# Re-pacing the expert-lookup turns of one chunk through the mixing work of the next, with new turn points on TensorE, ScalarE and VectorE

A Trainium2 kernel in raw Bass, reviewed for correctness before it was run.

## The reference

~~~python
import jax, jax.numpy as jnp
from jax import lax
import numpy as np
D_MODEL = 1024
BATCH = 1
SEQ = 1024
DEPTH = 1
D_MIX = D_MODEL
RET_HEADS = 4
RET_QK_DIM = 64
RET_V_DIM = 128
RET_QK = RET_HEADS * RET_QK_DIM
RET_WIDTH = RET_HEADS * RET_V_DIM
GDN_HEADS = 4
GDN_HEAD_DIM = 128
GDN_WIDTH = GDN_HEADS * GDN_HEAD_DIM
CONV_K = 4
CONV_CH = 3 * GDN_WIDTH
CHUNK = 128
ROPE_BASE = 10000.0
NORM_EPS = 1e-6
PEER_HEADS = 8
PEER_KEYS = 128
PEER_EXPERTS = PEER_KEYS * PEER_KEYS
PEER_QDIM = 256
PEER_HALF = PEER_QDIM // 2
PEER_TOPK = 16
PEER_BLOCK = 128
SPLITS = (RET_QK, RET_QK, RET_WIDTH, RET_WIDTH, GDN_WIDTH, GDN_WIDTH, GDN_WIDTH, GDN_WIDTH, GDN_HEADS, GDN_HEADS)
IN_COLS = sum(SPLITS)
kernel_name = 'hybrid_retention_gdn_peer'
def _rmsnorm(x, w):
    xf = x.astype(jnp.float32)
    y = xf * lax.rsqrt(jnp.mean(xf * xf, axis=-1, keepdims=True) + NORM_EPS)
    return (y * w.astype(jnp.float32)).astype(x.dtype)
def _heads(t, n_heads):
    b, t_len, _ = t.shape
    return t.reshape(b, t_len, n_heads, -1).transpose(0, 2, 1, 3)
def _rope(t):
    t_len, d = t.shape[-2], t.shape[-1]
    half = d // 2
    inv = ROPE_BASE ** (-jnp.arange(half, dtype=jnp.float32) / half)
    ang = jnp.arange(t_len, dtype=jnp.float32)[:, None] * inv[None, :]
    cos, sin = jnp.cos(ang), jnp.sin(ang)
    t1, t2 = t[..., :half], t[..., half:]
    return jnp.concatenate([t1 * cos - t2 * sin, t1 * sin + t2 * cos], axis=-1)
def _retention(q, k, v):
    b, h, t_len, dk = q.shape
    n = t_len // CHUNK
    lg = jnp.log1p(-jnp.exp2(-5.0 - jnp.arange(h, dtype=jnp.float32)))
    k = k * (dk ** -0.5)
    q = q.reshape(b, h, n, CHUNK, dk)
    k = k.reshape(b, h, n, CHUNK, dk)
    v = v.reshape(b, h, n, CHUNK, -1)
    idx = jnp.arange(CHUNK, dtype=jnp.float32)
    diff = idx[:, None] - idx[None, :]
    decay = jnp.where(diff >= 0, jnp.exp(lg[:, None, None] * jnp.maximum(diff, 0.0)), 0.0)
    scores = jnp.einsum('bhnid,bhnjd->bhnij', q, k) * decay[None, :, None]
    intra = jnp.einsum('bhnij,bhnje->bhnie', scores, v)
    k_dec = k * jnp.exp(lg[:, None] * (CHUNK - 1.0 - idx))[None, :, None, :, None]
    chunk_kv = jnp.einsum('bhncd,bhnce->nbhde', k_dec, v)
    chunk_decay = jnp.exp(lg * CHUNK)[None, :, None, None]
    def step(state, kv):
        return state * chunk_decay + kv, state
    _, s_prev = lax.scan(step, jnp.zeros_like(chunk_kv[0]), chunk_kv)
    q_dec = q * jnp.exp(lg[:, None] * (idx + 1.0))[None, :, None, :, None]
    inter = jnp.einsum('bhncd,nbhde->bhnce', q_dec, s_prev)
    return (intra + inter).reshape(b, h, t_len, -1)
def _gated_delta_rule(q, k, v, g, beta):
    b, h, t_len, dk = q.shape
    dv = v.shape[-1]
    n = t_len // CHUNK
    q = (q * (dk ** -0.5)).reshape(b, h, n, CHUNK, dk)
    k = k.reshape(b, h, n, CHUNK, dk)
    v = v.reshape(b, h, n, CHUNK, dv)
    g = g.reshape(b, h, n, CHUNK)
    beta = beta.reshape(b, h, n, CHUNK)
    gc = jnp.cumsum(g, axis=-1)
    causal = jnp.tril(jnp.ones((CHUNK, CHUNK), dtype=bool))
    strict = jnp.tril(jnp.ones((CHUNK, CHUNK), dtype=bool), -1)
    gdiff = gc[..., :, None] - gc[..., None, :]
    lmask = jnp.where(causal, jnp.exp(jnp.where(causal, gdiff, 0.0)), 0.0)
    kb = k * beta[..., None]
    kkt = jnp.einsum('bhnid,bhnjd->bhnij', kb, k) * lmask
    m = jnp.eye(CHUNK, dtype=kkt.dtype) + jnp.where(strict, kkt, 0.0)
    rhs = jnp.concatenate([v * beta[..., None], kb * jnp.exp(gc)[..., None]], axis=-1)
    sol = lax.linalg.triangular_solve(m, rhs, left_side=True, lower=True, unit_diagonal=True)
    u, w = sol[..., :dv], sol[..., dv:]
    attn = jnp.einsum('bhnid,bhnjd->bhnij', q, k) * lmask
    q_dec = q * jnp.exp(gc)[..., None]
    glast = gc[..., -1:]
    k_st = k * jnp.exp(glast - gc)[..., None]
    dec = jnp.exp(glast[..., 0])
    xs = tuple(jnp.moveaxis(t, 2, 0) for t in (q_dec, attn, u, w, k_st, dec))
    def step(state, inp):
        qd, at, uc, wc, ks, dc = inp
        v_new = uc - jnp.einsum('bhcd,bhde->bhce', wc, state)
        o = jnp.einsum('bhcd,bhde->bhce', qd, state) + jnp.einsum('bhij,bhje->bhie', at, v_new)
        state = state * dc[..., None, None] + jnp.einsum('bhcd,bhce->bhde', ks, v_new)
        return state, o
    s0 = jnp.zeros((b, h, dk, dv), dtype=q.dtype)
    _, o = lax.scan(step, s0, xs)
    return jnp.moveaxis(o, 0, 2).reshape(b, h, t_len, dv)
def _causal_short_conv(x, w):
    ch = x.shape[-1]
    return lax.conv_general_dilated(x, w[:, None, :], window_strides=(1,), padding=[(CONV_K - 1, 0)],
                                    dimension_numbers=('NWC', 'WIO', 'NWC'), feature_group_count=ch)
def _peer(h, wq, sub_keys, u_tab, v_tab):
    b, t_len, d = h.shape
    hb = h.reshape(-1, PEER_BLOCK, d)
    def block(xb):
        q = (xb @ wq).reshape(PEER_BLOCK, PEER_HEADS, 2, PEER_HALF)
        s = jnp.einsum('thpd,hpkd->thpk', q, sub_keys).astype(jnp.float32)
        s1, i1 = lax.top_k(s[:, :, 0], PEER_TOPK)
        s2, i2 = lax.top_k(s[:, :, 1], PEER_TOPK)
        cand = (s1[..., :, None] + s2[..., None, :]).reshape(PEER_BLOCK, PEER_HEADS, -1)
        cid = (i1[..., :, None] * PEER_KEYS + i2[..., None, :]).reshape(PEER_BLOCK, PEER_HEADS, -1)
        best, pos = lax.top_k(cand, PEER_TOPK)
        ids = jnp.take_along_axis(cid, pos, axis=-1).reshape(PEER_BLOCK, -1)
        gate = jax.nn.softmax(best, axis=-1).reshape(PEER_BLOCK, -1)
        act = jax.nn.gelu(jnp.einsum('tkd,td->tk', u_tab[ids], xb).astype(jnp.float32), approximate=False)
        return jnp.einsum('tk,tkd->td', (gate * act).astype(xb.dtype), v_tab[ids])
    return lax.map(block, hb).reshape(b, t_len, d)
def setup_inputs(seed: int = 0) -> dict:
    key = jax.random.key(seed)
    ks = jax.random.split(key, 16)
    f32 = jnp.float32
    def nrm(k, shape, scale):
        return jax.random.normal(k, shape, f32) * scale
    x = nrm(ks[0], (BATCH, SEQ, D_MODEL), 1.0)
    ln1_w = 1.0 + nrm(ks[1], (DEPTH, D_MODEL), 0.02)
    w_in = nrm(ks[2], (DEPTH, D_MODEL, IN_COLS), D_MODEL ** -0.5)
    ret_norm_w = 1.0 + nrm(ks[3], (DEPTH, RET_WIDTH), 0.02)
    conv_w = nrm(ks[4], (DEPTH, CONV_K, CONV_CH), CONV_K ** -0.5)
    A_log = jnp.log(jax.random.uniform(ks[5], (DEPTH, GDN_HEADS), f32, 1.0, 16.0))
    dt = jnp.exp(jax.random.uniform(ks[6], (DEPTH, GDN_HEADS), f32, np.log(1e-3), np.log(1e-1)))
    dt_bias = dt + jnp.log(-jnp.expm1(-dt))
    gdn_norm_w = 1.0 + nrm(ks[7], (DEPTH, GDN_HEAD_DIM), 0.02)
    w_out = nrm(ks[8], (DEPTH, D_MIX, D_MODEL), D_MIX ** -0.5)
    ln2_w = 1.0 + nrm(ks[9], (DEPTH, D_MODEL), 0.02)
    peer_wq = nrm(ks[10], (DEPTH, D_MODEL, PEER_HEADS * PEER_QDIM), D_MODEL ** -0.5)
    peer_keys = nrm(ks[11], (DEPTH, PEER_HEADS, 2, PEER_KEYS, PEER_HALF), PEER_HALF ** -0.5)
    peer_u = nrm(ks[12], (DEPTH, PEER_EXPERTS, D_MODEL), D_MODEL ** -0.5)
    peer_v = nrm(ks[13], (DEPTH, PEER_EXPERTS, D_MODEL), PEER_HEADS ** -0.5)
    lnf_w = 1.0 + nrm(ks[14], (D_MODEL,), 0.02)
    return {'x': x, 'ln1_w': ln1_w, 'w_in': w_in, 'ret_norm_w': ret_norm_w, 'conv_w': conv_w,
            'A_log': A_log, 'dt_bias': dt_bias, 'gdn_norm_w': gdn_norm_w, 'w_out': w_out,
            'ln2_w': ln2_w, 'peer_wq': peer_wq, 'peer_keys': peer_keys, 'peer_u': peer_u,
            'peer_v': peer_v, 'lnf_w': lnf_w}
def reference(x, ln1_w, w_in, ret_norm_w, conv_w, A_log, dt_bias, gdn_norm_w, w_out,
              ln2_w, peer_wq, peer_keys, peer_u, peer_v, lnf_w):
    f32 = jnp.float32
    offsets = [int(o) for o in np.cumsum(SPLITS)[:-1]]
    for l in range(DEPTH):
        h = _rmsnorm(x, ln1_w[l])
        proj = (h @ w_in[l]).astype(f32)
        rq, rk, rv, rg, gq, gk, gv, gz, ga, gb = jnp.split(proj, offsets, axis=-1)
        q_r = _rope(_heads(rq, RET_HEADS))
        k_r = _rope(_heads(rk, RET_HEADS))
        o_r = _retention(q_r, k_r, _heads(rv, RET_HEADS))
        mu = jnp.mean(o_r, axis=-1, keepdims=True)
        var = jnp.mean(jnp.square(o_r - mu), axis=-1, keepdims=True)
        o_r = ((o_r - mu) * lax.rsqrt(var + NORM_EPS)).transpose(0, 2, 1, 3).reshape(x.shape[0], x.shape[1], RET_WIDTH)
        y_r = o_r * ret_norm_w[l].astype(f32) * jax.nn.silu(rg)
        qkv = jax.nn.silu(_causal_short_conv(jnp.concatenate([gq, gk, gv], axis=-1), conv_w[l].astype(f32)))
        cq, ck, cv = jnp.split(qkv, 3, axis=-1)
        q_g = _heads(cq, GDN_HEADS)
        k_g = _heads(ck, GDN_HEADS)
        q_g = q_g * lax.rsqrt(jnp.sum(q_g * q_g, axis=-1, keepdims=True) + NORM_EPS)
        k_g = k_g * lax.rsqrt(jnp.sum(k_g * k_g, axis=-1, keepdims=True) + NORM_EPS)
        g_dec = -jnp.exp(A_log[l].astype(f32)) * jax.nn.softplus(ga + dt_bias[l].astype(f32))
        beta = jax.nn.sigmoid(gb)
        o_g = _gated_delta_rule(q_g, k_g, _heads(cv, GDN_HEADS),
                                g_dec.transpose(0, 2, 1), beta.transpose(0, 2, 1))
        o_g = _rmsnorm(o_g.transpose(0, 2, 1, 3), gdn_norm_w[l].astype(f32))
        y_g = o_g.reshape(x.shape[0], x.shape[1], GDN_WIDTH) * jax.nn.silu(gz)
        mixed = jnp.concatenate([y_r, y_g], axis=-1).astype(x.dtype)
        x = x + mixed @ w_out[l]
        h2 = _rmsnorm(x, ln2_w[l])
        x = x + _peer(h2, peer_wq[l], peer_keys[l], peer_u[l], peer_v[l])
    return _rmsnorm(x, lnf_w)
_drawn_inputs = setup_inputs
def setup_inputs(seed=0):
    import zlib
    import numpy as np
    out = dict(_drawn_inputs(seed))
    spreads = {}
    factors = {'ret_norm_w': 43.566, 'gdn_norm_w': 40.732, 'lnf_w': 23.71, 'ln2_w': 17.854}
    for name, (base, spread) in spreads.items():
        noise = np.random.default_rng([zlib.crc32(name.encode()), seed]).standard_normal(out[name].shape)
        drawn = base * np.exp(spread * noise) if base else spread * noise
        out[name] = __import__('jax').numpy.asarray(drawn.astype(out[name].dtype))
    for name, factor in factors.items():
        out[name] = (out[name] * factor).astype(out[name].dtype)
    return out
~~~

## The kernel before

This version passed the check below.

Parts that the change does not touch are left out, as marked.

~~~python
from contextlib import ExitStack
import concourse.bass as bass
import numpy as np
from concourse import mybir
ALU = mybir.AluOpType
ACT = mybir.ActivationFunctionType
AX = mybir.AxisListType.X
F32 = mybir.dt.float32
U32 = mybir.dt.uint32
P = 128
D = 1024
KT = D // P
SEQ = 1024
NCH = SEQ // P
H = 4
DV = 128
EPS = 1e-6
WB = 256
IN_BLOCKS, OUT_BLOCKS, Q_BLOCKS = 14, 4, 8
BLOCKS = IN_BLOCKS + OUT_BLOCKS + Q_BLOCKS
PH, TOPK, KEYS = 8, 16, 128
SLOTS = PH * TOPK
QUARTER = 4
TURNS = SLOTS // QUARTER
LAG = 6
RING = 8
LEVELS = 7
LOWEST = -3.0e38
COUNT0 = 64
LATE = 2
TAB = 1 + 1 + 1 + 1 + LEVELS + H
USES = (
    [("hT", 2, 0), ("hT", 2, 1), ("qk_in", 1, 0), ("vr_in", 1, 0), ("gR_in", 1, 0), ("conv_in", 3, 0),
     ("conv_in", 3, 1), ("conv_in", 3, 2), ("gG_in", 1, 0), ("ab_in", 1, 0), ("retT", 1, 0), ("ret_s", 1, 0),
     ("ret_norm", 1, 0), ("ret_state", 1, 0), ("gc_in", 1, 0), ("E", 1, 0), ("kbT", 1, 0),
     ("norm_in", 2, 0), ("norm_in", 2, 1), ("kst", 1, 0), ("vb", 1, 0), ("NT", 1, 0), ("attn", 1, 0)]
    + [(e, LEVELS, i) for i in range(LEVELS) for e in ("inv_P", "inv_T", "inv_TT")]
    + [("wT", 1, 0), ("vnew", 1, 0), ("gdn_norm", 1, 0), ("gdn_state", 1, 0), ("mT", 2, 0), ("mT", 2, 1),
       ("x2", 2, 0), ("x2", 2, 1), ("h2T", 2, 0), ("h2T", 2, 1)]
    + [("qT", 4, i) for i in range(4)] + [("scores", 4, i) for i in range(4)]
)
BANKS = 6
PACE = [1] * 60
NUSE = -(-len(USES) // BANKS) * BANKS
def build(nc, x, w, w_ab, keysT, u_tab, v_tab, cols, rows, head_rows, tables, rope, qdec, small, out):
    with ExitStack() as ctx:
        def sb(name, shape, dt=F32):
            return ctx.enter_context(nc.sbuf_tensor(name, [P, *shape], dt))
        def sem(name):
            return ctx.enter_context(nc.semaphore(name))
        tab = sb("tab", [TAB, P])
        ident, causal, strict, ones = (tab[:, i, :] for i in range(4))
        level_mask = [tab[:, 4 + i, :] for i in range(LEVELS)]
        ret_decay = tab[:, 4 + LEVELS:4 + LEVELS + H, :]
        ropes = sb("ropes", [3, NCH, 32])
        ret_qdec = sb("ret_qdec", [H, P])
        smalls = sb("smalls", [10])
        lnT = sb("lnT", [KT])
        conv_w = sb("conv_w", [12, 4])
        rowsb = sb("rowsb", [2, D])
        ln2_row, lnf_row = rowsb[:, 0, :], rowsb[:, 1, :]
        headsb = sb("headsb", [5 * P + 2 * H])
        retw_row, gdnw_row = headsb[:, 0:512], headsb[:, 512:640]
        a_log, dt_bias = headsb[:, 640:644], headsb[:, 644:648]
        neg_a = sb("neg_a", [H])
        eps_col = sb("eps_col", [1])
        w_ab_sb = sb("w_ab_sb", [KT, 2 * H])
        keys_sb = sb("keys_sb", [16, P])
        wbuf = [sb(f"wbuf{i}", [KT, WB]) for i in range(2)]
        x_in = sb("x_in", [D])
        x2 = sb("x2_row", [D])
        rowbuf = sb("rowbuf", [D])
        actT = sb("actT", [KT, P])
        qk_r = sb("qk_r", [2 * H, 2, 32])
        v_r = sb("v_r", [H, DV])
        gate_r = sb("gate_r", [H, DV])
        gate_g = sb("gate_g", [H, DV])
        ab = sb("ab", [2, H])
        conv_in = sb("conv_in", [12, P + 3])
        area = sb("area", [10, 256])
        ret_rot = area[:, 0:2, :].rearrange("p a (h z d) -> p (a h) z d", z=2, d=32)
        ret_tmp = area[:, 2:4, :].rearrange("p a (h z d) -> p (a h) z d", z=2, d=32)
        retT = area[:, 4:6, :].rearrange("p a (b t) -> p (a b) t", t=P)
        ret_qz = area[:, 2:4, :].rearrange("p a (b t) -> p (a b) t", t=P)
        ret_qd = area[:, 0:2, :].rearrange("p a (b t) -> p (a b) t", t=P)
        ret_kd = area[:, 7, :].rearrange("p (h d) -> p h d", d=64)
        ret_s = area[:, 8:10, :].rearrange("p a (b t) -> p (a b) t", t=P)
        flat = area[:, :, :].rearrange("p a b -> p (a b)")
        conv = flat[:, 0:1536].rearrange("p (c t) -> p c t", t=P)
        norms = flat[:, 1536:2560].rearrange("p (c t) -> p c t", t=P)
        cmask = sb("decayT", [H, P])
        expg = sb("expg", [H, P])
        vb = sb("vb", [H, DV])
        kst = sb("kst", [H, P])
        vnew = sb("vnew", [H, DV])
        qdT = sb("qdT", [H, P])
        state_g = sb("state_g", [H, DV])
        state_r = sb("state_r", [2, DV])
        arena = sb("arena", [16, 256])
        half = lambda i: arena[:, 2 * i:2 * i + 2, :].rearrange("p a (b t) -> p (a b) t", t=P)
# ... lines 101 to 125 left out
        gelu = sb("gelu", [SLOTS])
        weight = sb("weight", [SLOTS])
        diag = sb("diag", [TOPK, P])
        y_sb = diag[:, 0:D // P, :].rearrange("p k t -> p (k t)")
        bank = [ctx.enter_context(nc.psum_tensor(f"bank{i}", [P, 512], F32)) for i in range(BANKS)]
        y_ps = [ctx.enter_context(nc.psum_tensor(f"y_ps{i}", [P, 512], F32)) for i in range(2)]
        per_chunk = {
# ... lines 133 to 136 left out
            "sqrt2": 1, "h2": 1, "gate_in": 1, "gate_exp": 1, "routed": 1,
            "peer_in": 1, "ids_late": 1, "gelu": PH, "weight": PH, "diag": SLOTS, "yss": 1, "yms": 1,
            "sqrt_y": 1, "y_out": 1, "pe_done": 1,
        }
        for e, m, _ in USES:
            per_chunk[e] = m
        S = {e: sem(e) for e in per_chunk}
# ... lines 144 to 150 left out
        v_loaded = [sem(f"v_loaded{i}") for i in range(RING)]
        u_used, v_used = sem("u_used"), sem("v_used")
        mix_chain, peer_chain = sem("mix_chain"), sem("peer_chain")
        N_CONST = 11
        def event(name, n, i=0):
            return S[name], n * per_chunk[name] + i + 1
        def event_before(name, n):
            return S[name], n * per_chunk[name]
        def used(sem_, n, s):
            return sem_, n * SLOTS + (s + 1 + COUNT0)
        def follows(eng, name, n):
            if not isinstance(n, int) or n > 0:
                eng.wait_ge(*event_before(name, n))
        block = ctx.enter_context(nc.Block())
        @block.sync
# ... lines 166 to 186 left out
        def _(pool):
# ... lines 188 to 194 left out
            with pool.Fori(0, NCH) as n:
                pool.wait_ge(*event("peer_in", n))
                pool.sem_inc(passed, 1)
                for t in range(TURNS + LAG):
                    for q in range(QUARTER):
# ... lines 200 to 203 left out
                        if s < SLOTS:
                            pool.wait_ge(*used(u_used, n, s - RING))
                            pool.sem_inc(passed, 1)
                            gather(u_tab, urow[s % RING][:, :], s, u_loaded[s % RING])
                        s -= QUARTER * LAG
                        if s >= 0:
                            pool.wait_ge(*used(v_used, n, s - RING))
                            pool.sem_inc(passed, 1)
                            gather(v_tab, vrow[s % RING][:, :], s, v_loaded[s % RING])
        @block.tensor
        def _(pe):
# ... lines 215 to 232 left out
            def mix(n, turn):
                use = [0]
                def take():
# ... lines 236 to 240 left out
                    elif not isinstance(n, int) or n > 0:
                        v += NUSE
                        while v >= len(USES):
                            v -= BANKS
                        pe.wait_ge(*event(USES[v][0], n - 1, USES[v][2]))
# ... lines 246 to 259 left out
                def project_rows(full_event=True):
# ... lines 261 to 268 left out
                    given(last)
                    pe.wait_ge(full, n * len(USES) + use[0])
                    pe.sem_inc(w_free, 1)
                def project_cols():
# ... lines 273 to 282 left out
                    given(last)
                    pe.wait_ge(full, n * len(USES) + use[0])
                    pe.sem_inc(w_free, 1)
                turn()
# ... lines 287 to 314 left out
                pe.wait_ge(*event("vr_in", n))
                follows(pe, "ret_state", n)
                if isinstance(n, int):
                    pe.wait_ge(start_up, 3)
# ... lines 319 to 366 left out
                        last = mm(b[:, P * h:P * h + P], TT[:, h, :], Pm[:, h, :], start=True, stop=True)
                    given(last)
                    b = take()
                    for h in range(H):
                        last = mm(b[:, P * h:P * h + P], Pm[:, h, :], TT[:, h, :], start=True, stop=True)
                    given(last)
                    turn()
                pe.wait_ge(*event("inv_TT", n, LEVELS - 1))
                pe.wait_ge(*event("kbe", n))
                b = take()
                for h in range(H):
                    last = mm(b[:, P * h:P * h + P], kbe[:, h, :], TT[:, h, :], start=True, stop=True)
                given(last)
                pe.wait_ge(*event("wT", n))
                follows(pe, "gdn_state", n)
                b = take()
                for h in range(H):
                    mm(b[:, P * h:P * h + P], TT[:, h, :], vb[:, h, :], start=True, stop=False)
                    last = mm(b[:, P * h:P * h + P], wT[:, h, :], state_g[:, h, :], start=False, stop=True)
                given(last)
                turn()
                pe.wait_ge(*event("vnew", n))
                pe.wait_ge(*event("qd", n))
                b = take()
                for h in range(H):
                    mm(b[:, P * h:P * h + P], qdT[:, h, :], state_g[:, h, :], start=True, stop=False)
                    last = mm(b[:, P * h:P * h + P], attnT[:, h, :], vnew[:, h, :], start=False, stop=True)
                given(last)
                b = take()
                for h in range(H):
                    last = mm(b[:, P * h:P * h + P], kst[:, h, :], vnew[:, h, :], start=True, stop=True)
                given(last)
                turn()
                pe.wait_ge(*event("mixed", n))
                pe.wait_ge(*event("ret_mixed", n))
                for j in range(2):
                    transposes(lambda i: rowbuf[:, P * (4 * j + i):P * (4 * j + i) + P], 4)
                turn()
                pe.wait_ge(*event("mT", n, 1))
                for j in range(2):
                    project_rows()
                    turn()
                pe.wait_ge(*event("h2", n))
                for j in range(2):
                    transposes(lambda i: rowbuf[:, P * (4 * j + i):P * (4 * j + i) + P], 4)
                turn()
                pe.wait_ge(*event("h2T", n, 1))
                for j in range(4):
                    project_cols()
                    turn()
                for j in range(4):
                    pe.wait_ge(*event("qT", n, j))
                    b = take()
                    for i in range(4):
                        last = mm(b[:, P * i:P * i + P], qT[:, 4 * j + i, :], keys_sb[:, 4 * j + i, :],
                                  start=True, stop=True)
                    given(last)
                assert use[0] == len(USES) and blk[0] == BLOCKS
            pe.sem_inc(w_free, 2)
            pe.sem_inc(v_used, COUNT0)
            chunks(pe, mix, peer_turn, lambda n: None)
        @block.scalar
        def _(act):
            act.wait_ge(const_in, 16 * N_CONST)
            act.wait_ge(start_up, 3)
            A = nc.scalar.activation
            A(neg_a[:, :], a_log, ACT.Exp).then_inc(start_up, 1)
            def peer_turn(n, t):
                if t % QUARTER == 0 and 0 < t <= TURNS:
                    h = t // QUARTER - 1
                    act.wait_ge(*used(u_used, n, TOPK * h + TOPK - 1))
                    A(gelu[:, TOPK * h:TOPK * h + TOPK], dots[:, TOPK * h:TOPK * h + TOPK], ACT.Gelu
                      ).then_inc(S["gelu"], 1)
                if t % QUARTER == 1 and 1 < t <= TURNS + 1:
                    h = t // QUARTER - 1
                    act.wait_ge(*event("weight", n, h))
                    for k in range(TOPK):
                        s = TOPK * h + k
                        act.wait_ge(*used(v_used, n, s - TOPK))
                        A(diag[:, k, :], ident, ACT.Copy, scale=weight[:, s:s + 1]).then_inc(S["diag"], 1)
            def finish(n):
                act.wait_ge(*used(v_used, n, SLOTS - 1))
                A(y_sb[:, 0:512], y_ps[0][:, :], ACT.Square, accum_out=st[:, 60:61])
                A(y_sb[:, 512:1024], y_ps[1][:, :], ACT.Square, accum_out=st[:, 61:62]).then_inc(S["yss"], 1)
                act.wait_ge(*event("yms", n))
                A(st[:, 59:60], st[:, 58:59], ACT.Sqrt).then_inc(S["sqrt_y"], 1)
                act.wait_ge(S["y_out"], n + 2)
                act.dma_start(out[at(n)].rearrange("o p d -> (o p) d"), y_sb[:, :]).then_inc(y_stored, 16)
                act.wait_ge(y_stored, n * 16 + 16)
            def mix(n, turn):
                use = [0]
                def given():
                    u = use[0]
                    use[0] += 1
                    act.wait_ge(full, n * len(USES) + u + 1)
                    return bank[u % BANKS]
                def skip(k):
                    use[0] += k
                def heads(ap):
                    return ap[:, :].rearrange("p (h t) -> p h t", t=P)
                turn()
                act.wait_ge(*event("rms1", n))
                A(st[:, 1:2], st[:, 0:1], ACT.Sqrt).then_inc(S["sqrt1"], 1)
                turn()
                skip(2)
                for name, dst, f in (("qk_in", qk_r[:, :, :, :].rearrange("p h z d -> p (h z d)"), ACT.Copy),
                                     ("vr_in", v_r[:, :, :].rearrange("p h d -> p (h d)"), ACT.Copy),
                                     ("gR_in", gate_r[:, :, :].rearrange("p h d -> p (h d)"), ACT.Silu)):
                    if name == "qk_in":
                        follows(act, "ret_qd", n)
                    if name == "vr_in":
                        follows(act, "ret_state", n)
                    if name == "gR_in":
                        follows(act, "ret_mixed", n)
                    A(dst, given()[:, :], f).then_inc(S[name], 1)
                    turn()
                follows(act, "conv_done", n)
                for j in range(3):
                    A(conv_in[:, 4 * j:4 * j + 4, 3:P + 3], heads(given()), ACT.Copy).then_inc(S["conv_in"], 1)
                    turn()
                follows(act, "mixed", n)
                A(gate_g[:, :, :].rearrange("p h d -> p (h d)"), given()[:, :], ACT.Silu).then_inc(S["gG_in"], 1)
                turn()
# ... lines 490 to 494 left out
                A(st[:, 8:12], st[:, 4:8], ACT.Exp)
                A(st[:, 12:16], ab[:, 1, :], ACT.Exp, scale=-1.0).then_inc(S["exp_ab"], 1)
                act.wait_ge(*event("exp_ab", n))
                A(st[:, 16:20], st[:, 8:12], ACT.Ln, bias=1.0).then_inc(S["ln_ab"], 1)
                turn()
                skip(2)
                act.wait_ge(*event("ret_out_ready", n))
                A(st[:, 28:32], mv[:, :, 1], ACT.Sqrt, bias=eps_col[:, 0:1]).then_inc(S["sqrt_ret"], 1)
                turn()
                act.wait_ge(*event("conv_done", n))
                A(conv[:, :, :], conv[:, :, :], ACT.Silu).then_inc(S["silu_conv"], 1)
                act.wait_ge(*event("silu_conv", n))
                A(norms[:, :, :], conv[:, 0:8, :], ACT.Square).then_inc(S["sq"], 1)
                skip(1)
                act.wait_ge(*event("diff", n))
                A(cmask[:, :, :], cmask[:, :, :], ACT.Exp)
                A(st[:, 36:44], st[:, 44:52], ACT.Exp).then_inc(S["exp_diff"], 1)
                A(expg[:, :, :], heads(given()), ACT.Exp).then_inc(S["E"], 1)
                skip(1)
                for j in range(2):
                    b = given()
                    A(norms[:, 4 * j:4 * j + 4, :], heads(b), ACT.Sqrt, bias=eps_col[:, 0:1]).then_inc(S["norm_in"], 1)
                turn()
                skip(2)
                turn()
                skip(2)
                turn()
                for i in range(LEVELS):
                    skip(3)
                    turn()
                A(wT[:, :, :], heads(given()), ACT.Copy, scale=-1.0).then_inc(S["wT"], 1)
                A(vnew[:, :, :], heads(given()), ACT.Copy).then_inc(S["vnew"], 1)
                turn()
                b = given()
                for h in range(H):
                    last = A(qdT[:, h, :], b[:, P * h:P * h + P], ACT.Square, accum_out=st[:, 52 + h:53 + h])
                last.then_inc(S["gdn_ss"], 1)
                skip(1)
                act.wait_ge(*event("gdn_ms", n))
                A(st[:, 32:36], st[:, 24:28], ACT.Sqrt).then_inc(S["sqrt_gdn"], 1)
                turn()
                for j in range(2):
                    A(actT[:, 4 * j:4 * j + 4, :], heads(given()), ACT.Copy).then_inc(S["mT"], 1)
                turn()
                turn()
                turn()
                skip(2)
                act.wait_ge(*event("rms2", n))
                A(st[:, 1:2], st[:, 0:1], ACT.Sqrt).then_inc(S["sqrt2"], 1)
                for j in range(2):
                    A(actT[:, 4 * j:4 * j + 4, :], heads(given()), ACT.Copy).then_inc(S["h2T"], 1)
                turn()
                for j in range(4):
                    A(qT[:, 4 * j:4 * j + 4, :], heads(given()), ACT.Copy).then_inc(S["qT"], 1)
                    turn()
                for j in range(4):
                    A(scores[:, 4 * j:4 * j + 4, :], heads(given()), ACT.Copy).then_inc(S["scores"], 1)
                turn()
                act.wait_ge(*event("gate_in", n))
                A(best[:, :, :], best[:, :, :], ACT.Exp).then_inc(S["gate_exp"], 1)
                assert use[0] == len(USES)
            chunks(act, mix, peer_turn, finish)
        @block.vector
        def _(dve):
            V = nc.vector
            MIX_LINKS, PEER_LINKS = 45, 3
            V.memset(state_g[:, :, :], 0.0)
            V.memset(state_r[:, :, :], 0.0)
            V.memset(conv_in[:, :, 0:3], 0.0)
            dve.wait_ge(start_up, 2)
            V.memset(eps_col[:, :], EPS).then_inc(start_up, 1)
            dve.wait_ge(start_up, 4)
            V.tensor_scalar(neg_a[:, :], neg_a[:, :], -1.0, None, ALU.mult).then_inc(start_up, 1)
            dve.wait_ge(start_up, 5)
            dve.wait_ge(const_in, 16 * N_CONST)
            dve.sem_inc(u_used, COUNT0)
            dve.sem_inc(S["y_out"], 1)
            def peer_turn(n, t):
                if t == 0:
                    V.tensor_copy(h2[:, :], rowbuf[:, :])
                    V.tensor_copy(gate[:, :], gate_next[:, :])
                    dve.wait_ge(*used(v_used, n, -LATE * TOPK - 1))
                    V.tensor_copy(ids[:, 0:SLOTS - LATE * TOPK], ids_next[:, 0:SLOTS - LATE * TOPK]
                                  ).then_inc(S["peer_in"], 1)
                    dve.wait_ge(*event("peer_in", n))
                if t == LAG:
                    dve.wait_ge(*used(v_used, n, -1))
                    V.tensor_copy(ids[:, SLOTS - LATE * TOPK:], ids_next[:, SLOTS - LATE * TOPK:]
                                  ).then_inc(S["ids_late"], 1)
                if t < TURNS:
                    for s in range(QUARTER * t, QUARTER * t + QUARTER):
                        u = urow[s % RING][:, :]
                        dve.wait_ge(u_loaded[s % RING], n * (16 * SLOTS // RING) + 16 * (s // RING + 1))
                        V.tensor_tensor_reduce(out=u, in0=u, in1=h2[:, :], scale=1.0, scalar=0.0, op0=ALU.mult,
                                               op1=ALU.add, accum_out=dots[:, s:s + 1]).then_inc(u_used, 1)
                if t % QUARTER == 0 and 0 < t <= TURNS:
                    h = t // QUARTER - 1
                    c0, c1 = TOPK * h, TOPK * h + TOPK
                    dve.wait_ge(*event("gelu", n, h))
                    V.tensor_tensor(weight[:, c0:c1], gelu[:, c0:c1], gate[:, c0:c1], ALU.mult).then_inc(S["weight"], 1)
            def finish(n):
                base = n * PEER_LINKS
                dve.wait_ge(*event("yss", n))
                V.tensor_tensor(st[:, 57:58], st[:, 60:61], st[:, 61:62], ALU.add).then_inc(peer_chain, 1)
                dve.wait_ge(peer_chain, base + 1)
                V.tensor_scalar(st[:, 58:59], st[:, 57:58], 1.0 / D, EPS, ALU.mult, ALU.add).then_inc(S["yms"], 1)
                dve.wait_ge(*event("sqrt_y", n))
                V.reciprocal(st[:, 57:58], st[:, 59:60]).then_inc(peer_chain, 1)
                dve.wait_ge(peer_chain, base + 2)
                V.scalar_tensor_tensor(y_sb[:, 0:512], y_ps[0][:, :], st[:, 57:58], lnf_row[:, 0:512],
                                       ALU.mult, ALU.mult).then_inc(peer_chain, 1)
                V.scalar_tensor_tensor(y_sb[:, 512:1024], y_ps[1][:, :], st[:, 57:58], lnf_row[:, 512:1024],
                                       ALU.mult, ALU.mult).then_inc(S["y_out"], 1)
            def mix(n, turn):
                use, links = [0], [0]
                def given():
                    u = use[0]
                    use[0] += 1
                    dve.wait_ge(full, n * len(USES) + u + 1)
                    return bank[u % BANKS]
                def skip(k):
                    use[0] += k
                def link(ins, apart=False):
                    links[0] += 1
                    ins.then_inc(mix_chain, 1)
                    dve.wait_ge(mix_chain, n * MIX_LINKS + links[0])
                    if apart:
                        dve.sem_inc(passed, 1)
                def heads(ap):
                    return ap[:, :].rearrange("p (h t) -> p h t", t=P)
                def by_head(ap, k=P):
                    return ap.unsqueeze(2).broadcast_to([P, ap.shape[1], k])
                def each_head(ap):
                    return ap.unsqueeze(1).broadcast_to([P, H, P])
                turn()
                dve.wait_ge(x_loaded, n * 16 + 16)
                link(V.tensor_tensor_reduce(out=rowbuf[:, :], in0=x_in[:, :], in1=x_in[:, :], scale=1.0, scalar=0.0,
# ... lines 632 to 751 left out
                for i in range(LEVELS):
                    V.tensor_tensor(Pm[:, :, :], heads(given()), each_head(level_mask[i]), ALU.mult
                                    ).then_inc(S["inv_P"], 1)
                    b, b2 = given(), given()
                    dve.wait_ge(full, n * len(USES) + use[0])
                    V.tensor_tensor(T[:, :, :], T[:, :, :], heads(b), ALU.subtract).then_inc(S["inv_T"], 1)
                    V.tensor_tensor(TT[:, :, :], TT[:, :, :], heads(b2), ALU.subtract).then_inc(S["inv_TT"], 1)
                    turn()
                skip(2)
                turn()
                b, b2 = given(), given()
                dve.wait_ge(*event("gdn_ss", n))
                V.tensor_scalar(st[:, 24:28], st[:, 52:56], 1.0 / DV, EPS, ALU.mult, ALU.add).then_inc(S["gdn_ms"], 1)
                dve.wait_ge(full, n * len(USES) + use[0])
                for h in range(H):
                    last = V.scalar_tensor_tensor(state_g[:, h, :], state_g[:, h, :], expg[:, h, P - 1:P],
                                                  b2[:, P * h:P * h + P], ALU.mult, ALU.add)
                last.then_inc(S["gdn_state"], 1)
                dve.wait_ge(*event("gG_in", n))
                link(V.tensor_tensor(gate_g[:, :, :], gate_g[:, :, :], each_head(gdnw_row), ALU.mult))
                dve.wait_ge(*event("sqrt_gdn", n))
                link(V.reciprocal(st[:, 28:32], st[:, 32:36]))
                for h in range(H):
                    last = V.scalar_tensor_tensor(rowbuf[:, 512 + P * h:512 + P * h + P], b[:, P * h:P * h + P],
                                                  st[:, 28 + h:29 + h], gate_g[:, h, :], ALU.mult, ALU.mult)
                last.then_inc(S["gdn_norm"], 1)
                V.tensor_copy(st[:, 3:4], st[:, 28:29]).then_inc(S["mixed"], 1)
                turn()
                turn()
                skip(2)
                for j in range(2):
                    b = given()
                    if j == 0 and (not isinstance(n, int) or n > 0):
                        dve.wait_ge(*used(v_used, n - 1, 0))
                    V.tensor_tensor(x2[:, 512 * j:512 * j + 512], b[:, :], x_in[:, 512 * j:512 * j + 512], ALU.add
                                    ).then_inc(S["x2"], 1)
                    turn()
                dve.wait_ge(*event("x2", n, 1))
                link(V.tensor_tensor_reduce(out=rowbuf[:, :], in0=x2[:, :], in1=x2[:, :], scale=1.0, scalar=0.0,
                                            op0=ALU.mult, op1=ALU.add, accum_out=st[:, 2:3]))
                V.tensor_scalar(st[:, 0:1], st[:, 2:3], 1.0 / D, EPS, ALU.mult, ALU.add).then_inc(S["rms2"], 1)
                dve.wait_ge(*event("sqrt2", n))
                link(V.reciprocal(st[:, 2:3], st[:, 1:2]))
                V.scalar_tensor_tensor(rowbuf[:, :], x2[:, :], st[:, 2:3], ln2_row, ALU.mult, ALU.mult
                                       ).then_inc(S["h2"], 1)
                turn()
                skip(6)
                for j in range(4):
                    turn()
                dve.wait_ge(*event("scores", n, 3))
                dve.sem_inc(passed, 1)
                skip(4)
                def top16(count, src, vals, index):
                    for part in range(2):
                        o = 8 * part
                        for t in range(count):
                            last = V.max(vals(t)[:, o:o + 8], src(t))
                        link(last, apart=True)
                        for t in range(count):
                            last = V.max_index(index(t)[:, o:o + 8], vals(t)[:, o:o + 8], src(t))
                        if part == 0:
                            for t in range(count):
                                last = V.match_replace(src(t), vals(t)[:, 0:8], src(t), LOWEST)
                        link(last, apart=True)
                        turn()
                top16(16, lambda t: scores[:, t, :], lambda t: top_v[:, t, :], lambda t: top_i[:, t, :])
                V.tensor_copy(top_if[:, :, :], top_i[:, :, :])
                for h in range(PH):
                    last = V.tensor_tensor(
                        cand[:, h, :].rearrange("p (a b) -> p a b", b=TOPK),
                        top_v[:, 2 * h, :].unsqueeze(2).broadcast_to([P, TOPK, TOPK]),
                        top_v[:, 2 * h + 1, :].unsqueeze(1).broadcast_to([P, TOPK, TOPK]), ALU.add)
                link(last, apart=True)
                top16(PH, lambda t: cand[:, t, :], lambda t: best[:, t, :], lambda t: pos[:, TOPK * t:TOPK * t + TOPK])
                V.tensor_scalar(pos2[:, 0, :], pos[:, :], 4, None, ALU.logical_shift_right)
                link(V.tensor_scalar(pos2[:, 1, :], pos[:, :], TOPK - 1, None, ALU.bitwise_and))
                link(V.tensor_copy(pos_f[:, :, :], pos2[:, :, :]))
                link(V.tensor_copy(st[:, 52:60], best[:, :, 0]))
                V.tensor_tensor(best[:, :, :], best[:, :, :], by_head(st[:, 52:60], TOPK), ALU.subtract
                                ).then_inc(S["gate_in"], 1)
                iota_all = iota_f[:, :].unsqueeze(1).broadcast_to([P, SLOTS, TOPK])
                for z in range(2):
                    link(V.tensor_tensor(picked[:, :, :], by_head(pos_f[:, z, :], TOPK), iota_all, ALU.is_equal))
                    for h in range(PH):
                        last = V.tensor_tensor(picked[:, TOPK * h:TOPK * h + TOPK, :], picked[:, TOPK * h:TOPK * h + TOPK, :],
                                               top_if[:, 2 * h + z, :].unsqueeze(1).broadcast_to([P, TOPK, TOPK]), ALU.mult)
                    link(last)
                    link(V.tensor_reduce(sel[:, z, :], picked[:, :, :], AX, ALU.add))
                V.scalar_tensor_tensor(ids_next[:, :], sel[:, 0, :], float(KEYS), sel[:, 1, :], ALU.mult, ALU.add)
                dve.wait_ge(*event("gate_exp", n))
                link(V.tensor_reduce(st[:, 52:60], best[:, :, :], AX, ALU.add))
                link(V.reciprocal(st[:, 52:60], st[:, 52:60]))
                V.tensor_tensor(gate_next[:, :].rearrange("p (h k) -> p h k", k=TOPK), best[:, :, :],
                                by_head(st[:, 52:60], TOPK), ALU.mult).then_inc(S["routed"], 1)
                dve.wait_ge(*event("routed", n))
                assert links[0] == MIX_LINKS, links
                assert use[0] == len(USES), use
            chunks(dve, mix, peer_turn, finish)
def at(n):
    return slice(n, n + 1) if isinstance(n, int) else bass.ds(n, 1)
def chunks(eng, mix, peer_turn, finish):
    def together(n, first=False, mixing=True):
        t, mark = [0], [0]
        def turn():
            mark[0] += 1
            for _ in range(PACE[mark[0] - 1]):
                one()
        def one():
            if t[0] < TURNS + LAG:
                if t[0] == LAG - 1 and not first:
                    finish(n - 1)
                peer_turn(n, t[0])
                t[0] += 1
        if mixing:
            mix(n + 1, turn)
            print("marks", eng.engine, mark[0], t[0])
        while t[0] < TURNS + LAG:
            one()
    mix(0, lambda: None)
    together(0, first=True)
    with eng.Fori(1, NCH - 1) as n:
        together(n)
    together(NCH - 1, mixing=False)
    finish(NCH - 1)
def shape_tables():
    i = np.arange(P)
    tables = np.zeros((P, TAB, P), np.float32)
    tables[:, 0] = np.eye(P)
    tables[:, 1] = i[:, None] <= i[None, :]
    tables[:, 2] = i[:, None] < i[None, :]
    tables[:, 3] = 1.0
    for l in range(LEVELS):
        r, c = i[:, None] >> l, i[None, :] >> l
        tables[:, 4 + l] = (r % 2 == 1) & (c == r - 1)
    lg = np.log1p(-np.exp2(-5.0 - np.arange(H)))
    diff = (i[None, :] - i[:, None]).astype(np.float64)
    for h in range(H):
        tables[:, 4 + LEVELS + h] = np.where(diff >= 0, np.exp(lg[h] * np.maximum(diff, 0)), 0) * 64 ** -0.5
    inv = np.float32(10000.0) ** (-np.arange(32, dtype=np.float32) / np.float32(32))
    ang = (np.arange(SEQ, dtype=np.float32)[:, None] * inv[None, :].astype(np.float32)).reshape(NCH, P, 32)
    ang = ang.transpose(1, 0, 2).astype(np.float64)
    rope = np.stack([np.cos(ang), np.sin(ang), -np.sin(ang)], 1).astype(np.float32)
    of = np.array([[2 * j + p // 64 for j in range(2)] for p in range(P)])
    here = (np.arange(H)[None, :] % 2 == i[:, None] // 64).astype(np.float64)
    qdec = (np.exp(lg[:, None] * (i + 1.0)[None, :])[None] * here[:, :, None]).astype(np.float32)
    small = np.concatenate([np.exp(lg[None, :] * (P - 1.0 - i)[:, None]) * 64 ** -0.5, np.exp(lg[of] * P), here], 1)
    return tables, rope, qdec, np.ascontiguousarray(small, np.float32)
def kernel(**inputs):
    import concourse.bacc as bacc
    from concourse.bass_utils import run_bass_kernel_spmd
    a = {k: np.asarray(v) for k, v in inputs.items()}
    def tiles(m, block):
        return m.reshape(KT, P, -1, block).transpose(2, 1, 0, 3)
    w_in = a["w_in"][0]
    w = np.concatenate([tiles(w_in[:, 0:IN_BLOCKS * WB], WB), tiles(a["w_out"][0], WB), tiles(a["peer_wq"][0], WB)])
    w_ab = tiles(w_in[:, IN_BLOCKS * WB:], 2 * H)[0]
    cols = np.concatenate([a["ln1_w"][0].reshape(KT, P).T,
                           a["conv_w"][0].reshape(4, 12, P).transpose(2, 1, 0).reshape(P, 48)], 1)
    head_rows = np.concatenate([a["ret_norm_w"][0], a["gdn_norm_w"][0], a["A_log"][0], a["dt_bias"][0]])
    tables, rope, qdec, small = shape_tables()
    arrays = {
        "x": a["x"].reshape(NCH, P, D), "w": w, "w_ab": w_ab,
        "keysT": a["peer_keys"][0].reshape(16, KEYS, P).transpose(2, 0, 1),
        "u_tab": a["peer_u"][0], "v_tab": a["peer_v"][0], "cols": cols,
        "rows": np.stack([a["ln2_w"][0], a["lnf_w"]]), "head_rows": head_rows,
        "tables": tables, "rope": rope, "qdec": qdec, "small": small,
    }
    nc = bacc.Bacc("TRN2", target_bir_lowering=False, num_devices=1)
    arrays = {k: np.ascontiguousarray(v) for k, v in arrays.items()}
    args = [nc.dram_tensor(k, v.shape, mybir.dt.from_np(v.dtype), kind="ExternalInput").ap() for k, v in arrays.items()]
    args.append(nc.dram_tensor("y", (NCH, P, D), F32, kind="ExternalOutput").ap())
    build(nc, *args)
    r = run_bass_kernel_spmd(nc, [arrays], core_ids=[0])
    return r.results[0]["y"].reshape(1, SEQ, D)
~~~

## The change

The kernel runs the expert lookup of chunk n between the steps of the mixing layers of chunk n+1. The change spreads the lookup turns more evenly: a 0/1 table `PACE` says at which marks a turn runs, and eight marks are placed over the routing tail on TensorE, ScalarE and VectorE. All three engines now pass the same forty marks, and an assert checks this. Because the last lookup products now come just before the next chunk begins, VectorE waits for its own products and weights before it overwrites `h2` and `gate`.

~~~diff
--- before.py
+++ after.py
@@ -39,9 +39,10 @@
        ("x2", 2, 0), ("x2", 2, 1), ("h2T", 2, 0), ("h2T", 2, 1)]
     + [("qT", 4, i) for i in range(4)] + [("scores", 4, i) for i in range(4)]
 )
 BANKS = 6
-PACE = [1] * 60
+PACE = [1, 1, 1, 0, 1, 0, 1, 0, 1, 1, 0, 1, 1, 1, 0, 1, 1, 1, 1, 1, 1, 1, 1, 1, 1, 1, 0, 1, 1, 0, 1, 0,
+        1, 1, 1, 1, 1, 1, 1, 1]
 NUSE = -(-len(USES) // BANKS) * BANKS
 def build(nc, x, w, w_ab, keysT, u_tab, v_tab, cols, rows, head_rows, tables, rope, qdec, small, out):
     with ExitStack() as ctx:
         def sb(name, shape, dt=F32):
@@ -420,8 +421,10 @@
                     for i in range(4):
                         last = mm(b[:, P * i:P * i + P], qT[:, 4 * j + i, :], keys_sb[:, 4 * j + i, :],
                                   start=True, stop=True)
                     given(last)
+                for _ in range(8):
+                    turn()
                 assert use[0] == len(USES) and blk[0] == BLOCKS
             pe.sem_inc(w_free, 2)
             pe.sem_inc(v_used, COUNT0)
             chunks(pe, mix, peer_turn, lambda n: None)
@@ -548,11 +551,14 @@
                     A(qT[:, 4 * j:4 * j + 4, :], heads(given()), ACT.Copy).then_inc(S["qT"], 1)
                     turn()
                 for j in range(4):
                     A(scores[:, 4 * j:4 * j + 4, :], heads(given()), ACT.Copy).then_inc(S["scores"], 1)
-                turn()
+                for _ in range(5):
+                    turn()
                 act.wait_ge(*event("gate_in", n))
                 A(best[:, :, :], best[:, :, :], ACT.Exp).then_inc(S["gate_exp"], 1)
+                for _ in range(3):
+                    turn()
                 assert use[0] == len(USES)
             chunks(act, mix, peer_turn, finish)
         @block.vector
         def _(dve):
@@ -570,8 +576,10 @@
             dve.sem_inc(u_used, COUNT0)
             dve.sem_inc(S["y_out"], 1)
             def peer_turn(n, t):
                 if t == 0:
+                    dve.wait_ge(*used(u_used, n, -1))
+                    follows(dve, "weight", n)
                     V.tensor_copy(h2[:, :], rowbuf[:, :])
                     V.tensor_copy(gate[:, :], gate_next[:, :])
                     dve.wait_ge(*used(v_used, n, -LATE * TOPK - 1))
                     V.tensor_copy(ids[:, 0:SLOTS - LATE * TOPK], ids_next[:, 0:SLOTS - LATE * TOPK]
@@ -814,8 +822,9 @@
                                 last = V.match_replace(src(t), vals(t)[:, 0:8], src(t), LOWEST)
                         link(last, apart=True)
                         turn()
                 top16(16, lambda t: scores[:, t, :], lambda t: top_v[:, t, :], lambda t: top_i[:, t, :])
+                turn()
                 V.tensor_copy(top_if[:, :, :], top_i[:, :, :])
                 for h in range(PH):
                     last = V.tensor_tensor(
                         cand[:, h, :].rearrange("p (a b) -> p a b", b=TOPK),
@@ -836,14 +845,16 @@
                         last = V.tensor_tensor(picked[:, TOPK * h:TOPK * h + TOPK, :], picked[:, TOPK * h:TOPK * h + TOPK, :],
                                                top_if[:, 2 * h + z, :].unsqueeze(1).broadcast_to([P, TOPK, TOPK]), ALU.mult)
                     link(last)
                     link(V.tensor_reduce(sel[:, z, :], picked[:, :, :], AX, ALU.add))
+                    turn()
                 V.scalar_tensor_tensor(ids_next[:, :], sel[:, 0, :], float(KEYS), sel[:, 1, :], ALU.mult, ALU.add)
                 dve.wait_ge(*event("gate_exp", n))
                 link(V.tensor_reduce(st[:, 52:60], best[:, :, :], AX, ALU.add))
                 link(V.reciprocal(st[:, 52:60], st[:, 52:60]))
                 V.tensor_tensor(gate_next[:, :].rearrange("p (h k) -> p h k", k=TOPK), best[:, :, :],
                                 by_head(st[:, 52:60], TOPK), ALU.mult).then_inc(S["routed"], 1)
+                turn()
                 dve.wait_ge(*event("routed", n))
                 assert links[0] == MIX_LINKS, links
                 assert use[0] == len(USES), use
             chunks(dve, mix, peer_turn, finish)
@@ -863,9 +874,9 @@
                 peer_turn(n, t[0])
                 t[0] += 1
         if mixing:
             mix(n + 1, turn)
-            print("marks", eng.engine, mark[0], t[0])
+            assert mark[0] == len(PACE), mark
         while t[0] < TURNS + LAG:
             one()
     mix(0, lambda: None)
     together(0, first=True)
~~~

## The check

The check is the build for the chip, then a run in the instruction-level simulator with its race detector on. The run must end, and the outputs must be finite and agree with the reference within bounds. The ways it can end:

A. it passes
B. a data race: two accesses to the same memory (SBUF, PSUM or DRAM) that nothing orders, a PSUM bank conflict among them
C. a semaphore race: a wait that different increments can meet, or an increment or clear that is not ordered with a wait and can change what the wait sees
D. deadlock or hang: instructions wait on each other for ever, whether the build finds the cycle, the simulator stops, or the run times out
E. NaN or inf turns up in an output or on the way
F. wrong values: finite, but they differ from the reference by more than the check allows
G. a read of memory that was never written or still holds another tile's data, or an access out of bounds
H. the build refuses the kernel: no space, an operand or instruction that the hardware rules do not allow, or a check of the builder such as low-precision accumulation
I. the chip stops the program with an error

## The review, before the run

**Mark counts.** The new table has 40 entries, eight of them zero, so 32 turns run inside `mix`. Turns 32 to 37 run in the trailing `while`. From the first level mark to the qT marks, the three engines show the same sequence. After the qT marks:
- TensorE adds 8.
- ScalarE has 5 + 3.
- VectorE has 2 (`top16`) + 1 + 2 (`top16`) + 2 (the z loop) + 1 = 8.

ScalarE shows 39 marks in the visible lines, so one must lie in the omitted lines around the a/b projection. The 32 + 8 shape of the table fits that. Too few marks would trip `assert mark[0] == len(PACE)` at build.

**Start of a chunk, same-engine hazards.** This is what the new pace really alters. Turn 31 now sits at mark 40 and the last `weight` product (t = 32) comes after `mix`. No mixing link now separates them from turn 0 of the next chunk.
- `h2` is overwritten while the last product could still read it. `used(u_used, n, -1)` is n·128 + 64, which is every earlier product plus COUNT0.
- `gate` is overwritten after the last `weight` product. `follows(dve, "weight", n)` waits for n·8.
- For n = 0 the first wait is 64, already given by `dve.sem_inc(u_used, COUNT0)`, and the second is skipped.
- `ids` keeps its `v_used` waits in turns 0 and LAG.
- `gate_next` and `ids_next` are covered by the `routed` wait.
- `dots` is safe because VectorE has waited for every `gelu` event.

**Mixing against lookup.**
- `rowbuf` is read in turn 0, and the `peer_in` wait precedes its next write, as before.
- `x2` is overwritten only after `used(v_used, n - 1, 0)`. That is turn 6, now at mark 10, while the write is before mark 26.
- `finish` moves from mark 6 to mark 9. It uses st 57 to 61. The visible mixing code touches that range only in the tail (52:60), after `sqrt_y` was waited on.
- `y_sb` lies over `diag`. ScalarE still waits for `y_stored` before diag of head 0 in turn 5.

**Order without turns.** `mix(0, lambda: None)` already ran with no turns between its steps, and the last chunk runs its turns back to back. Within one chunk, zeros in `PACE` therefore take away no ordering that either side needed alone.

**Deadlock, visible marks.** Same-turn waits are VectorE on ScalarE at t = 4k, ScalarE on TensorE at t = 4k+1, and both ways in `finish`.
- t = 16, 17, 20, 21 fall at marks 22, 23, 26, 28. None of the mixing work before those marks needs work placed after them.
- t = 24 is mark 33. ScalarE has evacuated `scores` by then, and head 5 needs only products through turn 23.
- t = 28 is mark 37. ScalarE gives `gelu` there before it waits for `gate_in`, which VectorE posts after its own mark 37. `gate_exp` comes before ScalarE's mark 38, and VectorE waits for it after mark 39.
- t = 29 is mark 38 and needs TensorE turn 29 at the same mark. TensorE has no mixing work left there.

The Pool queue waits two turns back on both rings, so it follows turn order whatever the pace.

**Least trusted place.** `finish` at mark 9 makes ScalarE and VectorE wait on each other there, and TensorE at mark 10 may then depend on it. VectorE's mixing lines for marks 2 to 15 are omitted. If its work before mark 9 needed ScalarE work after mark 9, this would hang. The earlier pacing already had VectorE waiting on ScalarE at mark 9 and ScalarE waiting on that result at mark 10. Only a one-mark misalignment remains possible, and the visible marks show none.

**Other checks.** `MIX_LINKS` stays 45, because no link was added. Each `V.max` still follows either an ordinary instruction or `sem_inc(passed, 1)`. Bank order in `take()` is unchanged. Arithmetic, shapes and dtypes are untouched.

Chances: A 86, B 4, C 1, D 5, E 0.5, F 1, G 0.5, H 1.5, I 0.5.

Forecast: A

## The result

The version passed the check.

## An earlier try

An earlier version of this change failed with a data race:

~~~text
RaceCondition: Single-core race (core 0)
WRITE(gate) without proper synchronization with prior op READ(gate) which is DVE instruction #915, but this WRITE is only synchronized with DVE instructions through #914.
Prior Instruction I-8319 : DVE TensorTensor wait:S[gelu]>=8 out=[dt.float32@weight_set+112:[[128, 128], [1, 16]]] in=[dt.float32@gelu_set+112:[[128, 128], [1, 16]], dt.float32@gate_set+112:[[128, 128], [1, 16]]] op=AluOpType.mult  update:S[weight]++1
Current Instruction I-8326 : DVE TensorCopy out=[dt.float32@gate_set:[[128, 128], [1, 128]]] in=[dt.float32@gate_next_set:[[128, 128], [1, 128]]] 
  F
~~~

From that version to this one:

~~~diff
--- before.py
+++ after.py
@@ -571,18 +571,20 @@
             V.memset(eps_col[:, :], EPS).then_inc(start_up, 1)
             dve.wait_ge(start_up, 4)
             V.tensor_scalar(neg_a[:, :], neg_a[:, :], -1.0, None, ALU.mult).then_inc(start_up, 1)
             dve.wait_ge(start_up, 5)
             dve.wait_ge(const_in, 16 * N_CONST)
             dve.sem_inc(u_used, COUNT0)
             dve.sem_inc(S["y_out"], 1)
             def peer_turn(n, t):
                 if t == 0:
+                    dve.wait_ge(*used(u_used, n, -1))
+                    follows(dve, "weight", n)
                     V.tensor_copy(h2[:, :], rowbuf[:, :])
                     V.tensor_copy(gate[:, :], gate_next[:, :])
                     dve.wait_ge(*used(v_used, n, -LATE * TOPK - 1))
                     V.tensor_copy(ids[:, 0:SLOTS - LATE * TOPK], ids_next[:, 0:SLOTS - LATE * TOPK]
                                   ).then_inc(S["peer_in"], 1)
                     dve.wait_ge(*event("peer_in", n))
                 if t == LAG:
                     dve.wait_ge(*used(v_used, n, -1))
                     V.tensor_copy(ids[:, SLOTS - LATE * TOPK:], ids_next[:, SLOTS - LATE * TOPK:]
~~~

## Which parts matter

Each of these was run through the same check:

- the change without its part at lines 43 to 43 (from `PACE = [1] * 60`) of the kernel before: was refused by the build ("AssertionError: [40] /   line 213, in build: @block.tensor /   line 429, in _: chunks(pe, mix, peer_turn, lambda n: None)")
- the change without its part at lines 424 to 424 (from `assert use[0] == len(USES) and blk[0] == BLOCKS`) of the kernel before: was refused by the build ("AssertionError: [32] /   line 214, in build: @block.tensor /   line 428, in _: chunks(pe, mix, peer_turn, lambda n: None)")
- the change without its part at lines 552 to 574 (from `turn()`) of the kernel before: was refused by the build ("AssertionError: [33] /   line 431, in build: @block.scalar /   line 559, in _: chunks(act, mix, peer_turn, finish)")

## Why

**The gate.** In turn 0 VectorE writes `V.tensor_copy(gate[:, :], gate_next[:, :])`. The last reader of the old `gate` is the head 7 product of the previous chunk, at t = 32. The new `PACE` has 40 entries with 32 ones, so turns 0 to 31 run inside `mix` and turn 32 falls in the trailing `while`. VectorE does nothing in turns 33 to 37. Its next work is turn 0 of the following chunk, because `mix` there starts with `turn()` (the last chunk has no `mix` and begins with turn 0 in the `while`). Both operations are on one engine, and without a wait nothing that the race detector counts puts the end of the read before the write.

The earlier try shows this. The named reader waits for `S[gelu]>=8` and writes `weight_set+112`. With eight increments per chunk, that is n = 0, h = 7, columns 112 to 127. The flagged write is therefore turn 0 of chunk 1, "only synchronized with DVE instructions through #914", one short of the product. `follows(dve, "weight", n)` closes it: it waits for n·8, which is 8 when n = 1, and the eighth increment is made by that product. The failed try and the passing version differ only by this line and the one before it.

**Why the old pace did not need it.** VectorE then had four marks fewer, 36, with 32 of them up to the `qT` marks. At one turn per mark, t = 32 ran at mark 33, inside the first `top16`. Many `link` waits and the `routed` wait followed before the next turn 0.

**The h2 copy.** `dve.wait_ge(*used(u_used, n, -1))` waits for 128n + 64, exactly the earlier products plus `COUNT0`. This wait may be redundant. The head 7 weight product already waits for the `gelu` event, and ScalarE posts that only after `used(u_used, n, TOPK * h + TOPK - 1)`, the last product. The tool's "through #914" fits that, and the `h2` copy, which stands before the `gate` copy, was not the access reported. A version with only one of the two waits was not run.

**Small slips here.** `event("weight", n)` in place of the count before the chunk would wait for n·8 + 1. That increment comes from a product later on the same engine, so VectorE would wait for itself (not run).

**The marks.** Refused builds confirm the counts:
- TensorE has 32 marks without its new loop, so 40 with it.
- ScalarE has 33 with its old single `turn()`, and 33 − 1 + 8 = 40.
- With the old `PACE` of 60 entries, the build stops at TensorE's 40.
- VectorE's 40 follows from the passing build.

The assert compares totals only. It does not check that equal marks stand beside compatible work.

**Cross-engine waits in the tail.**
- ScalarE's fifth turn after `scores` is mark 37, t = 28, and posts `gelu` for head 6.
- VectorE consumes that at its own mark 37, the last of the second `top16`, and only afterwards posts `gate_in`.
- ScalarE waits for `gate_in` after its mark 37. It posts `gate_exp` before its mark 38.
- VectorE waits for `gate_exp` after its mark 39.

Each holder's work comes first in code order, so no cycle closes. With ScalarE's `gate_in` wait moved ahead of mark 37, ScalarE would wait for VectorE, which would be waiting for `gelu` at mark 37 (not run).

**finish.** It now sits at turn 5, mark 9. Part of VectorE's code around that mark is left out above. The passing run shows that it ends and that the detector is quiet, but not by how much margin.

**Not settled.** The evidence does not show whether both new waits are needed, whether other 0/1 tables of the same length would hold, or what the change does for speed.

## On a chip

The skill page "VectorE: DVE Perf Modes" reports a same-engine read after write going stale on trn2 with no semaphore between, but the `gate` hazard is a write after a read, so nothing shown tells whether the earlier try would have gone wrong on a chip. The passing version carries a semaphore wait there, so it does not depend on the answer. Its speed on a chip, and the real meeting of the engines at the new marks, were not shown.

## The review in hindsight

The forecast was right. The deciding step was the section on the start of a chunk, which says that the new pace puts the last product and the last `weight` product directly before turn 0 and that "No mixing link now separates them from turn 0 of the next chunk". It then checked the two waits with numbers, n·128 + 64 and n·8. The earlier try failed at exactly the `gate` half of this.

One real flaw concerns `h2`: "`h2` is overwritten while the last product could still read it". That was taken as a hazard the first wait must close. The head 7 weight product already waits for `gelu`, and ScalarE posts `gelu` only after the last product's `u_used` increment, so the order existed. The review relied on the same `gelu` waits for `dots` five bullets later. The slip does not touch the forecast.

The inference that one ScalarE mark lies in the omitted lines was sound: the refused build with 33 marks confirms 40. The place named as least trusted, `finish` at mark 9, held.

## What to carry to other kernels

When interleaved work is re-paced, list the last operations of one round and the first of the next on each engine, and ask which wait between them remains. Here waits belonging to other work had ordered a read of `gate` before its next write, and moving the read behind them gave a race on a single engine. For each such pair, follow the waits the earlier instruction already carries: they can cover earlier work on which the awaited increment depends, but not the instruction itself. An assert on the number of marks catches unequal totals and does not show that the marks line up.
